# Hybrid decoder with convolution, latent and sparse attention, experts, gated linear recurrence

A Trainium2 kernel in raw Bass, and a series of changes to it. Each change is traced through the code, then its result is given.

The kernel keeps the hidden state on chip and runs a convolution layer, two mixture-of-experts blocks, a latent attention layer and then `layer2` twice, with a separate program for each engine and hand-placed semaphores between them. In `layer2`, SP fetches weight units into three slots of `ring`, and GpSimd splits each unit, except the two of each `c1`, into an upper part in slots 3 to 5 and a lower part that replaces the unit in its own slot. `sb_both` frees the `_parts` tensor before it allocates the fp32 one, so `ring_parts` and `ring` name the same bytes. TensorE multiplies the parts by `mm3` into PSUM tiles and raises `pj_done`; ScalarE moves each tile out in `land` and raises `pj_copied`, which `bank` waits for before a PSUM bank is reused. The order of all of this is the list `MAKES`, followed by eight output units for each layer.

## The inputs

The reference program's inputs, by name, type and shape:

~~~text
x: float32 [1, 256, 1024]
meta_tokens: float32 [16, 1024]
norm_mix_g: float32 [2, 1024]
norm_ffn_g: float32 [2, 1024]
conv_w_in: float32 [1, 1024, 3072]
conv_w: float32 [1, 3, 1, 1024]
conv_w_out: float32 [1, 1024, 1024]
kv_norm_g: float32 [1024]
w_dkv: float32 [1024, 320]
ckv_norm_g: float32 [256]
w_ukv: float32 [256, 2048]
w_dq: float32 [1, 1024, 384]
cq_norm_g: float32 [1, 384]
w_uq: float32 [1, 384, 1536]
w_o: float32 [1, 1024, 1024]
w_grp: float32 [2, 1024, 8]
w_exp: float32 [2, 1024, 64]
w_gate: float32 [2, 64, 1024, 256]
w_up: float32 [2, 64, 1024, 256]
w_down: float32 [2, 64, 256, 1024]
final_norm_g: float32 [1024]
pre_norm_2: float32 [2, 1024]
post_norm_2: float32 [2, 1024]
w_in_2: float32 [2, 1024, 7704]
hgrn_lb_logits_2: float32 [2, 1024]
hgrn_out_norm_2: float32 [2, 128]
cmp_pos_k_2: float32 [2, 32, 128]
cmp_w1_k_2: float32 [2, 4096, 128]
cmp_b1_k_2: float32 [2, 128]
cmp_w2_k_2: float32 [2, 128, 128]
cmp_pos_v_2: float32 [2, 32, 128]
cmp_w1_v_2: float32 [2, 4096, 128]
cmp_b1_v_2: float32 [2, 128]
cmp_w2_v_2: float32 [2, 128, 128]
w_out_2: float32 [2, 2048, 1024]
~~~

## The kernel

This version passes the check below. Parts that the changes do not touch are left out, as marked.

~~~python
from contextlib import ExitStack
import concourse.bass as bass
from concourse import mybir
F32 = mybir.dt.float32
F32R = mybir.dt.float32r
I32 = mybir.dt.int32
U32 = mybir.dt.uint32
ALU = mybir.AluOpType
ACT = mybir.ActivationFunctionType
AX = mybir.AxisListType.X
P = 128
D = 1024
DC = D // P
META = 16
SEQ = 256
T = META + SEQ
TT = 3
TP = TT * P
HEADS = 8
EPS = 1e-6
UNIT = 2048
RING = 6
PAIRS_OF_SLOTS = RING // 2
G = 8
EG = 8
NE = G * EG
QUADS = NE // 4
SLOT = 32
ROUNDS = -(-T // SLOT)
QU = 12
MLA_SCALE = 192.0 ** -0.5
NSA_SCALE = 128.0 ** -0.5
MASKED = -1e30
NCMP = 15
LEVELS = (64, 32, 16, 8, 4, 2)
CHUNK = 64
PAIRS = 2 * HEADS
LN_LEAST = 2.0 ** -63
CONV_UNITS = 16
MLA_UNITS = 12
L2_UNITS = 42
ARENA = 30440
F_F, F_Q, F_NQ, F_KS, F_KW, F_KC, F_VC, F_HZ, F_NZ = 0, 8, 16, 24, 26, 28, 30, 32, 40
SPLITS = dict(hq=1024, hf=1024, hi=1024, hz=1024, nq=1024, kc=256, vc=256, ks=256, vs=256, kw=256, vw=256, ng=24, nz=1024)
def units_2():
# ... lines 46 to 49 left out
    out = []
    for name, kind, to in (("hf", "f", F_F), ("hq", "f", F_Q), ("hi", "v", 0), ("kc", "f", F_KC), ("vc", "f", F_VC),
                           ("ks", "f", F_KS), ("kw", "f", F_KW), ("nq", "f", F_NQ), ("vs", "v", 4), ("vw", "v", 5),
                           ("nz", "f", F_NZ), ("hz", "f", F_HZ)):
        for u in range(SPLITS[name] // 256):
            out.append((first[name] + 256 * u, kind, to + u * (2 if kind == "f" else 1)))
    return out, first["ng"]
COLUMNS_2, GATE_COLUMN = units_2()
UNITS_2 = [(kind, to) for _, kind, to in COLUMNS_2]
U_HF, U_HI, U_KC, U_VC, U_KS, U_KW, U_NQ, U_VS, U_VW, U_NZ, U_HZ = 0, 8, 12, 13, 14, 15, 16, 20, 21, 22, 26
FIRST = [("unit", u) for u in range(U_KC)]
JOBS = [[("unit", U_KC), ("unit", U_VC)],
        [("unit", U_KS)],
        [("unit", U_KW), ("rot", U_KS)],
        [("c1", 0), ("unit", U_NQ), ("rot", U_KW)],
        [("c1", 1), ("unit", U_NQ + 1), ("rot", U_NQ)],
        [("c2", 0), ("c2", 1), ("unit", U_NQ + 2), ("rot", U_NQ + 1)],
        [("unit", U_NQ + 3), ("crot", 0), ("rot", U_NQ + 2)],
        [("unit", U_VS), ("rot", U_NQ + 3)],
        [("unit", U_VW)]]
BEFORE_HEADS = [("unit", U_NZ), ("unit", U_NZ + 1)]
IN_HEADS = [("unit", u) for u in range(U_NZ + 2, U_HZ + 4)]
MAKES = FIRST + [m for job in JOBS for m in job] + BEFORE_HEADS + IN_HEADS
def tiles_2():
    at, out = 0, {}
    for what, n in MAKES:
        at += 2 if what == "unit" else 1
        out[what, n] = at
    return out, at
MADE, LAYER_TILES = tiles_2()
CONST = dict(ident=128, ones=128, upper=128, iota=(ROUNDS + 1) * SLOT, rounds=ROUNDS, revidx=8, valid=3,
             mask=P, cmask=2 * NCMP, cvalid=2 * NCMP, reset=SEQ, lev=7 * P,
             cosm=T, sinm=T, rotm=P, cosn=SEQ, sinn=SEQ, rotn=32, cosc=NCMP, sinc=NCMP)
VEC = dict(mix0=8, mix1=8, ffn0=8, ffn1=8, convw=24, kvg=8, ckvg=2, cqg=3, fing=8,
           pre0=8, pre1=8, post0=8, post1=8, lbl=16, on0=1, on1=1,
           b1k0=1, b1k1=1, b1v0=1, b1v1=1, posk0=32, posk1=32, posv0=32, posv1=32,
           w2k0=128, w2k1=128, w2v0=128, w2v1=128, wng0=192, wng1=192, wr0=576, wr1=576)
def offsets(table):
    at, out = 0, {}
    for k, n in table.items():
        out[k] = (at, n)
        at += n
    return out, at
CONST_AT, CONST_N = offsets(CONST)
VEC_AT, VEC_N = offsets(VEC)
class Turns:
    def __init__(self, eng):
        self.eng, self.seen = eng, {}
    def next(self, sem, k=1):
        self.seen[sem.name] = self.seen.get(sem.name, 0) + k
        self.eng.wait_ge(sem, self.seen[sem.name])
class Chain(Turns):
    def __init__(self, eng, sem):
        super().__init__(eng)
        self.sem = sem
    def link(self, ins, sem=None):
        sem = sem or self.sem
        ins.then_inc(sem, 1)
        self.next(sem)
def build(nc, h_in, consts_in, vecs_in, dense, experts, out):
    with ExitStack() as ctx:
        def sb(name, shape, dt=F32):
            return ctx.enter_context(nc.sbuf_tensor(name, shape, dt))
        def sem(name):
            return ctx.enter_context(nc.semaphore(name))
        def sb_both(name, shape, split=None):
            with nc.sbuf_tensor(name + "_parts", split or shape, F32R) as parts:
                pass
            return sb(name, shape), parts
# ... lines 119 to 131 left out
        psum = ctx.enter_context(nc.psum_tensor("banks", [P, 8, 512], F32))
        flat = psum[:, :, :].rearrange("p b n -> p (b n)")
        def C(name):
            a, n = CONST_AT[name]
            return consts[:, a:a + n]
        def V(name, of=vecs):
            a, n = VEC_AT[name]
            return of[:, a:a + n]
        class Place:
            def __init__(self, at=0, of=None):
                self.at, self.of = at, arena if of is None else of
            def __call__(self, *shape):
# ... lines 144 to 149 left out
                if len(shape) == 2:
                    v = v.rearrange("p (a b) -> p a b", a=shape[0])
                if len(shape) == 3:
                    v = v.rearrange("p (a b c) -> p a b c", a=shape[0], b=shape[1])
                return v
        eps_set, tokens_in, const_in = sem("eps_set"), sem("tokens_in"), sem("const_in")
        landed = [sem(f"landed{s}") for s in range(RING)]
        nrm_sq, nrm_sum, nrm_root, nrm_out = (sem(n) for n in ("nrm_sq", "nrm_sum", "nrm_root", "nrm_out"))
        dve_chain, act_chain = sem("dve_chain"), sem("act_chain")
        cv_pe, cv_c, cv_y = sem("cv_pe"), sem("cv_c"), sem("cv_y")
        pr_done, pr_add = sem("pr_done"), sem("pr_add")
        MOE = ("landed0 landed1 landed2 landed3 landed4 landed5 used lg_done xr_done xr_ready dg_ready exp_done "
               "route_ready rank_done iter_ready st_ready stw_ready stw_done prep_done xs_ready sw_ready silu_done h_ready "
               "ht_done ht_ready dn_done ya_ready yd_ready cmb_done add_done").split()
        moe_sem = [{n: sem(f"m{layer}_{n}") for n in MOE} for layer in range(2)]
        ml = {n: sem(f"mla_{n}") for n in ("a_done a_copied kr_copied pj_done pj_copied krot_done kr_ready rot_done q_ready sc_done "
                                           "mx_ready e_done p_ready pt_done pt_copied pv_done o_ready").split()}
        b2 = {n: sem(f"b2_{n}") for n in (
            "lb_d lb_e pj_done pj_copied ng_done gate_ready sig_done lin_ready ln_done lv_d lv_e lv_kq lv_mm lv_at "
            "av_done o_copied osq osum oroot o_h rope_done kp_ready crope_done csc_done cs_ready ce_done "
            "sc_done mx_ready e_done p_ready pt_done pta_copied ptb_copied pv_done o_n "
            "wo_done wo_copied x_new landed0 landed1 landed2 w_hi w_ready n_new n_hi n_lo oh_hi oh_lo on_hi on_lo").split()}
        stored = sem("stored")
        a = Place()
        cv_n, cv_yt = a(DC, T), a(DC, T)
        cv_csb, cv_z, cv_t = a(2, T), a(T + 2), a(T)
        a = Place()
        mo_n, mo_row = a(DC, TP), a(TT, D)
        mo_xs, mo_st, mo_stw, mo_sw = a(DC, P), a(TT, 4, SLOT), a(TT, 4, SLOT), a(TP)
        mo_silu, mo_h, mo_ht, mo_y = a(2 * P), a(2 * P), a(2, P), a(D)
        mo_rank, mo_w, mo_a, mo_tmp = a(TT, NE), a(TT, NE), a(TT, NE), a(TT, NE)
        r8 = [a(TT, 8) for _ in range(10)]
        r1 = [a(TT) for _ in range(10)]
        r_c, r_gt, r_n = a(1), a(ROUNDS), a(1)
        a = Place()
        ml_kv, ml_q = a(DC, T), a(DC, T)
        ml_ckv, ml_ckvn, ml_cq, ml_cqn, ml_sq = a(2, T), a(2, T), a(3, T), a(3, T), a(5, T)
        ml_kr, ml_krz, ml_rt = a(T), a(2, T), a(4, T)
        ml_kn, ml_v, ml_qn = a(HEADS, T), a(TT, D), a(HEADS, T)
        ml_qr = a(HEADS // 2, T)
        ml_e, ml_pt = [a(3 * P + T), a(3 * P + T)], [a(2 * T), a(2 * T)]
        ml_st = [(a(TT), a(TT), a(TT)) for _ in range(2)]
        ml_o = a(HEADS, T)
        a = Place()
        b_at_0 = a.at
        b_n, b_p, b_v = a(DC, SEQ), a(48, SEQ), a(6, 2, SEQ)
        over = a.at
        b_g, b_k, b_b, b_ke, b_qe = (a(HEADS, SEQ) for _ in range(5))
        under = a.at
        b_at = a(PAIRS, P)
        b_lb, b_lbi, b_lbt, b_bl, n_gate = a(2, 8), a(2, 8), a(2, 8), a(8), a(2, 24)
        n_rt = a(2, SEQ)
        n_c1 = [a(2, NCMP), a(2, NCMP)]
        b_d = hT[:, :, :].rearrange("p c t -> p (c t)")[:, 0:HEADS * SEQ]
        ax = VEC_AT["wr0"][0]
        b_ax = vecs[:, ax:ax + HEADS * P].rearrange("p (h t) -> p h t", h=HEADS)
        a = Place(b_at_0, arena_parts)
        n_parts, p_parts, v_parts = a(DC, SEQ), a(48, SEQ), a(12, SEQ)
        b_ns = [p_parts[:, F_F:F_F + DC, :], n_parts]
        b_ohs = [p_parts[:, F_Q:F_Q + HEADS, :], p_parts[:, F_HZ:F_HZ + HEADS, :]]
        b_ons = [v_parts[:, 0:HEADS, :], p_parts[:, F_NZ:F_NZ + HEADS, :]]
        a = Place(over)
        n_kp = [a(32, 2, NCMP), a(32, 2, NCMP)]
        assert a.at <= over + HEADS * SEQ
        a = Place(over)
        n_kc, n_vc, n_crt = a(2, NCMP), a(2, P), a(2, NCMP)
        a = Place(over + HEADS * SEQ)
        n_e = [a(2, 3 * P) for _ in range(2)]
        n_pt = [a(2, 4 * P) for _ in range(2)]
        n_st = [(a(4), a(4), a(4)) for _ in range(2)]
        n_cs, n_cmx, n_csum = a(2, HEADS * NCMP), a(2 * HEADS), a(2 * HEADS)
        assert a.at <= over + 3 * HEADS * SEQ
        def wide(v):
            return v.rearrange("p a b -> p (a b)")
        block = ctx.enter_context(nc.Block())
        @block.sync
        def _(sp):
# ... lines 227 to 231 left out
            def load_dense(*uses):
                nonlocal n_dense
                for use in uses:
                    s = n_dense % RING
                    if free[s]:
                        sp.wait_ge(*free[s])
                    sp.dma_start(ring[:, s, :], dense[n_dense]).then_inc(landed[s], 16)
                    n_dense += 1
                    free[s] = use
            def load_experts(layer):
                m = moe_sem[layer]
                slots = [(n_dense + u) % RING for u in range(RING)]
                for u in range(RING):
                    if free[slots[u]]:
                        sp.wait_ge(*free[slots[u]])
                    sp.dma_start(ring[:, slots[u], :], experts[layer, 0, u]).then_inc(m[f"landed{u}"], 16)
                sp.wait_ge(m["iter_ready"], 1)
                last = sp.value_load(n_last[0:1, layer:layer + 1], min_val=QUADS - 1, max_val=QUADS * ROUNDS - 1)
                def load(i, u):
                    quad = i % QUADS if u < RING else (i + 1) % QUADS
                    sp.wait_ge(m["used"], i * QU + (u + 1))
                    sp.dma_start(ring[:, slots[u % RING], :], experts[layer, quad, (u + RING) % QU])\
                      .then_inc(m[f"landed{u % RING}"], 16)
                with sp.Fori(0, last) as i:
                    for u in range(QU):
# ... lines 257 to 268 left out
            def load_2(use):
                nonlocal n_2
                slot = n_2 % PAIRS_OF_SLOTS
                sp.wait_ge(*free[slot])
                sp.dma_start(ring[:, slot, :], dense[n_dense + n_2]).then_inc(b2[f"landed{slot}"], 16)
                n_2 += 1
                free[slot] = use
# ... lines 276 to 282 left out
            for c in range(0, DC, 2):
                sp.wait_ge(b2["x_new"], 2 * DC + c + 2)
                sp.dma_start(out[:, c * SEQ:(c + 2) * SEQ], wide(x2[:, c:c + 2, :])).then_inc(stored, 16)
            sp.wait_ge(stored, 16 * DC // 2)
        @block.tensor
        def _(pe):
            t = Turns(pe)
            n_unit, n_res, n_tile, n_2, n_split = 0, 0, 0, 0, 0
            def mm(o, lhsT, rhs, k, n):
                return pe.matmul(o, lhsT, rhs, start=(k == 0), stop=(k == n - 1))
            def unit(a, b):
                nonlocal n_unit
                s = n_unit % RING
                n_unit += 1
                pe.wait_ge(landed[s], 16 * ((n_unit - 1) // RING + 1))
                return ring[:, s, 0:a * b].rearrange("p (a b) -> p a b", a=a)
            def mm3(o, lhsT, rhs, k, n):
                pe.matmul(o, lhsT[0], rhs[0], start=(k == 0), stop=False)
                pe.matmul(o, lhsT[0], rhs[1], start=False, stop=False)
                return pe.matmul(o, lhsT[1], rhs[0], start=False, stop=(k == n - 1))
            def unit_2(a, b):
                nonlocal n_2
                slot, n_2 = n_2 % PAIRS_OF_SLOTS, n_2 + 1
                pe.wait_ge(b2[f"landed{slot}"], 16 * ((n_2 - 1) // PAIRS_OF_SLOTS + 1))
                return ring[:, slot, 0:a * b].rearrange("p (a b) -> p a b", a=a)
            def split_unit():
                nonlocal n_2, n_split
                slot, n_2, n_split = n_2 % PAIRS_OF_SLOTS, n_2 + 1, n_split + 1
                pe.wait_ge(b2["w_ready"], n_split)
                return [ring_parts[:, x, :].rearrange("p (a b) -> p a b", a=8) for x in (PAIRS_OF_SLOTS + slot, slot)]
            def norm_sum(sq, n, w, bank):
                for c in range(n):
                    t.next(nrm_sq)
                    m = mm(psum[:, bank, 0:w], C("ones"), sq[:, c, :], c, n)
                m.then_inc(nrm_sum, 1)
            def normed(n):
                for _ in range(n):
                    t.next(nrm_out)
                    yield
# ... lines 322 to 348 left out
            def moe(layer):
# ... lines 350 to 371 left out
                def prep(n):
                    pe.wait_ge(s["st_ready"], n)
                    for c in range(DC):
                        for i in range(TT):
                            m = mm(flat[:, c * P:c * P + P], mo_row[:, i, c * P:c * P + P], wide(mo_st[:, i]), i, TT)
                    m.then_inc(s["prep_done"], 1)
                def combine(i):
                    pe.wait_ge(s["ya_ready"], i + 1)
                    pe.wait_ge(s["yd_ready"], i + 1)
                    pe.wait_ge(s["sw_ready"], i + 1)
                    for c in range(DC):
                        pe.wait_ge(s["add_done"], i * DC + (c if c >= 2 else 1))
                        pe.matmul(psum[:, 6 + c % 2, 0:T], mo_y[:, c * P:c * P + P], mo_sw[:, 0:T],
                                  start=True, stop=True).then_inc(s["cmb_done"], 1)
# ... lines 386 to 388 left out
                with pe.Fori(0, n) as i:
                    def weights(u):
                        pe.wait_ge(s[f"landed{u % RING}"], i * 32 + 16 * (u // RING + 1))
                        return ring[:, slots[u % RING], :].rearrange("p (e n) -> p e n", e=4)
                    pe.wait_ge(s["xs_ready"], i + 1)
# ... lines 394 to 418 left out
            def mla():
# ... lines 420 to 444 left out
                def tile(n=4):
                    nonlocal n_out
                    if n_out >= n:
                        pe.wait_ge(ml["pj_copied"], n_out - n + 1)
                    n_out += 1
                    return 7 if n == 1 else (n_out - 1) % 4
# ... lines 451 to 477 left out
                def queries(h, n=4):
                    nonlocal w
                    at, of = heads[h]
                    if at == 0:
                        w = unit(3, of * P)
                    b = tile(n)
                    for k in range(3):
                        m = mm(psum[:, b, 0:T], w[:, k, at * P:at * P + P], ml_cqn[:, k, :], k, 3)
                    m.then_inc(ml["pj_done"], 1)
# ... lines 487 to 497 left out
                def scores(h):
                    if h >= 2:
                        pe.wait_ge(ml["e_done"], h - 1)
                        pe.wait_ge(ml["pj_copied"], 19 + h)
                    for i in range(TT):
                        n, keys = min(P, T - i * P), min(T, i * P + P)
# ... lines 504 to 537 left out
            def layer2(layer):
# ... lines 539 to 543 left out
                def both(views, index):
                    return [x[index] for x in views]
                def normed_2(k):
                    if fresh[k]:
                        t.next(b2["n_lo"])
                        fresh[k] = False
                def bank(only=None):
                    nonlocal n_tile
                    n_tile += 1
                    if only is None:
                        if n_tile > 4:
                            pe.wait_ge(b2["pj_copied"], n_tile - 4)
                        return (n_tile - 1 - first_tile) % 4
                    pe.wait_ge(b2["pj_copied"], n_tile - 1)
                    return only
                def tile(u, half, only=None):
# ... lines 560 to 572 left out
                def make(what, n):
                    if what == "unit":
                        tile(n, 0)
                        tile(n, 1)
                        return
                    if what == "rot":
                        pe.wait_ge(b2["pj_copied"], first_tile + MADE["unit", n])
                        src = b_p[0:32, UNITS_2[n][1]:UNITS_2[n][1] + 2, :]
                        m = mm(psum[0:32, bank(), :], C("rotn")[0:32, :], wide(src), 0, 1)
                    if what == "c1":
                        o = psum[:, bank(), 0:2 * NCMP]
                        t.next(b2["kp_ready"])
                        for part in range(2):
                            v = unit_2(16, P)
                            for k in range(16):
                                m = mm(o, v[:, k, :], wide(n_kp[n][:, 16 * part + k]), 16 * part + k, 32)
                    if what == "c2":
                        o = psum[:, bank(), :]
                        pe.wait_ge(b2["pj_copied"], first_tile + MADE["c1", n])
                        if n == 0:
                            m = mm(o[:, 0:2 * NCMP], V(f"w2k{layer}"), wide(n_c1[0]), 0, 1)
                        else:
                            for g in range(2):
                                m = mm(o[0:NCMP, g * P:g * P + P], n_c1[1][:, g, :], V(f"w2v{layer}"), 0, 1)
                    if what == "crot":
                        o = psum[0:32, bank(), 0:2 * NCMP]
                        pe.wait_ge(b2["pj_copied"], first_tile + MADE["c2", 0])
                        m = mm(o, C("rotn")[0:32, :], wide(n_kc[0:32]), 0, 1)
                    m.then_inc(b2["pj_done"], 1)
                for m in FIRST:
                    make(*m)
                wng = [x.rearrange("p (k n) -> p k n", k=8) for x in (wng_hi[:, :], V(f"wng{layer}", vecs_parts))]
                for i in range(2):
                    for k in range(8):
# ... lines 607 to 610 left out
                for job in range(9):
                    for m in JOBS[job]:
                        make(*m)
                    for part in range(2):
                        heads = range(4 * part, 4 * part + 4)
                        if job:
                            pe.wait_ge(b2["lv_at"], 18 * layer + 2 * job - (part == 0 and job < 8))
                        if job < 8:
                            t.next(b2["lv_kq"])
# ... lines 620 to 630 left out
                for h in range(HEADS):
# ... lines 632 to 635 left out
                    m = mm(flat[:, at + P:at + SEQ], v[1], b_at[:, 2 * h + 1, :], 1, 2)
                m.then_inc(b2["av_done"], 1)
                make(*BEFORE_HEADS[1])
                t.next(b2["osq"])
                for i in range(4):
                    m = mm(psum[:, 4 + i, :], C("ones"), b_d[:, i * 512:i * 512 + 512], 0, 1)
                m.then_inc(b2["osum"], 1)
                def scores(h):
                    if h >= 2:
# ... lines 645 to 652 left out
                t.next(b2["rope_done"], 6)
                pe.wait_ge(b2["pj_copied"], n_tile)
                scores(0)
                scores(1)
                t.next(b2["crope_done"])
                t.next(b2["oroot"])
                for i in range(2):
                    for h in range(HEADS):
                        at = (i * HEADS + h) * NCMP
                        m = mm(psum[:, 6, at:at + NCMP], b_p[:, F_NQ + h, i * P:i * P + P], n_kc[:, h // 4, :], 0, 1)
                m.then_inc(b2["csc_done"], 1)
                def part_out(u, half, source, b):
                    nonlocal w
                    if half == 0:
                        w = split_unit()
                    for k in range(8):
                        if source and u == half == 0:
                            t.next(b2["on_lo"])
                        m = mm3(psum[:, b, 0:SEQ], both(w, (slice(None), k, slice(half * P, half * P + P))),
                                both((b_ohs, b_ons)[source], (slice(None), k, slice(None))), 8 * source + k, 16)
                    m.then_inc(b2["wo_done"], 1)
                def beside(h, half):
                    if h < len(IN_HEADS):
                        tile(IN_HEADS[h][1], half, 7)
                    elif half:
                        if h == len(IN_HEADS):
                            t.next(b2["oh_lo"], 4)
                        u = h - len(IN_HEADS)
                        part_out(u, 0, 0, 2 * u)
                        part_out(u, 1, 0, 2 * u + 1)
# ... lines 683 to 710 left out
                for u in range(2, 4):
                    if u == 3:
                        t.next(b2["o_n"], HEADS)
                        pe.wait_ge(b2["pj_copied"], n_tile)
                    part_out(u, 0, 0, 2 * u)
                    part_out(u, 1, 0, 2 * u + 1)
                for u in range(4):
                    part_out(u, 0, 1, 2 * u)
                    part_out(u, 1, 1, 2 * u + 1)
                pe.wait_ge(b2["wo_copied"], DC * layer + 1)
                norm_sum(b_qe, DC, SEQ, 0)
            conv()
# ... lines 723 to 729 left out
        def _(act):
            t = Chain(act, act_chain)
            def square(o, i):
                act.activation(o, i, ACT.Square).then_inc(nrm_sq, 1)
            def norm_root(n, w, bank):
                t.next(nrm_sum)
                act.activation(root[:, 0:w], psum[:, bank, 0:w], ACT.Sqrt, scale=1.0 / n, bias=eps[:, :]).then_inc(nrm_root, 1)
            def copy(o, i):
                return act.activation(o, i, ACT.Copy)
            def conv():
# ... lines 740 to 744 left out
                for j in range(4):
                    for half in range(2):
                        act.wait_ge(cv_pe, 6 * j + 3 + half)
                        copy(cv_csb[:, half, :], psum[:, 3 * half + 1, 0:T]).then_inc(cv_c, 1)
            def moe(layer):
                s = moe_sem[layer]
# ... lines 751 to 761 left out
                def tokens(n):
                    act.wait_ge(s["prep_done"], n)
                    copy(wide(mo_xs), flat[:, 0:D]).then_inc(s["xs_ready"], 1)
                tokens(1)
                act.wait_ge(s["iter_ready"], 1)
                n = act.value_load(n_iter[0:1, layer:layer + 1], min_val=QUADS, max_val=QUADS * ROUNDS)
                with act.Fori(0, n) as i:
# ... lines 769 to 771 left out
                    act.wait_ge(s["stw_done"], i + 2)
                    copy(mo_sw[:, :], psum[:, 2, 0:TP]).then_inc(s["sw_ready"], 1)
                    act.wait_ge(s["used"], i * QU + 10)
                    copy(mo_y[:, 0:512], psum[:, 4, :]).then_inc(s["ya_ready"], 1)
                for c in range(DC):
                    act.wait_ge(s["add_done"], n * DC + (c + 2))
# ... lines 778 to 781 left out
            def mla():
# ... lines 783 to 787 left out
                t.next(ml["a_done"])
                copy(ml_kr[:, :], psum[:, 2, 0:T]).then_inc(ml["kr_copied"], 1)
                copy(ml_cq[:, 2, :], psum[:, 3, 0:T]).then_inc(ml["a_copied"], 1)
                act.wait_ge(nrm_out, 4 * DC)
                norm_root(256, T, 7)
# ... lines 793 to 804 left out
                def copy_next(only=None):
                    nonlocal n_out
                    o, rows, w = to[n_out]
                    t.next(ml["pj_done"])
                    copy(o, psum[0:rows, n_out % 4 if only is None else only, 0:w]).then_inc(ml["pj_copied"], 1)
                    n_out += 1
                def exps(h):
                    _, least, total = ml_st[h % 2]
                    t.next(ml["mx_ready"])
                    for i in range(TT):
                        n, keys = min(P, T - i * P), min(T, i * P + P)
                        b, at, to_ = 2 * (h % 2) + i // 2, (0, P, 0)[i], (0, P, 3 * P)[i]
                        m = act.activation(ml_e[h % 2][0:n, to_:to_ + keys], psum[0:n, b, at:at + keys], ACT.Exp,
                                           scale=MLA_SCALE, bias=least[0:n, i:i + 1], accum_out=total[0:n, i:i + 1])
                    m.then_inc(ml["e_done"], 1)
# ... lines 820 to 824 left out
                exps(0)
                exps(1)
                for h in range(HEADS):
                    t.next(ml["pt_done"])
                    pt, b = ml_pt[h % 2], 4 + h % 2
                    copy(pt[:, 0:2 * T - P], psum[:, b, 0:2 * T - P]).then_inc(ml["pt_copied"], 1)
                    n = T - 2 * P
                    copy(pt[0:n, 2 * T - P:2 * T - P + n], psum[0:n, b, 2 * T - P:2 * T - P + n]).then_inc(ml["pt_copied"], 1)
                    if h + 3 < HEADS:
                        copy_next(7)
                    if h + 2 < HEADS:
                        exps(h + 2)
                    t.next(ml["pv_done"])
                    copy(ml_o[:, h, :], psum[:, 6, 0:T]).then_inc(ml["o_ready"], 1)
            n_tile = 0
            def land(what, n, layer, halves=(0, 1), only=None):
                nonlocal n_tile
                for half in halves if what == "unit" else (0,):
                    b = (n_tile - LAYER_TILES * layer) % 4 if only is None else only
                    t.next(b2["pj_done"])
                    n_tile += 1
                    if what == "unit":
                        kind, to = UNITS_2[n]
                        o = b_v[:, to, half, :] if kind == "v" else (b_ke if n < U_HF + 4 else b_p)[:, to + half, :]
                        m = act.activation(o, psum[:, b, 0:SEQ], ACT.Silu if n >= U_NZ else ACT.Copy)
                    if what == "rot":
                        if n != U_KS:
                            t.next(b2["rope_done"])
                        m = copy(wide(n_rt[0:32]), psum[0:32, b, :])
                    if what == "c1":
                        m = act.activation(wide(n_c1[n]), psum[:, b, 0:2 * NCMP], ACT.Silu, bias=V(f"b1{'kv'[n]}{layer}"))
                    if what == "c2":
                        if n == 0:
                            m = copy(wide(n_kc), psum[:, b, 0:2 * NCMP])
                        else:
                            m = copy(wide(n_vc[0:NCMP]), psum[0:NCMP, b, 0:2 * P])
                    if what == "crot":
                        m = copy(wide(n_crt[0:32]), psum[0:32, b, 0:2 * NCMP])
                    m.then_inc(b2["pj_copied"], 1)
            def layer2(layer):
                for c in range(DC):
                    t.next(b2["x_new"])
                    square(b_qe[:, c, :], x2[:, c, :])
                norm_root(D, SEQ, 7)
                for c in range(DC):
                    t.next(b2["n_new"])
                    copy(b_ns[0][:, c, :], b_n[:, c, :]).then_inc(b2["n_hi"], 1)
                for m in FIRST[:4]:
                    land(*m, layer)
                t.next(b2["lin_ready"])
                f = wide(b_ke)
                act.wait_ge(b2["pj_copied"], LAYER_TILES * layer + 8)
                act.activation(wide(b_g), f, ACT.Sigmoid)
                act.activation(wide(b_k), f, ACT.Sigmoid, scale=-1.0).then_inc(b2["sig_done"], 1)
                for m in FIRST[4:8]:
                    land(*m, layer)
                t.next(b2["lin_ready"])
                act.activation(wide(b_g), wide(b_g), ACT.Ln).then_inc(b2["ln_done"], 1)
                for m in FIRST[8:]:
# ... lines 884 to 899 left out
                t.next(b2["av_done"])
                copy(wide(b_ke), flat[:, 2048:4096]).then_inc(b2["o_copied"], 1)
                land(*BEFORE_HEADS[1], layer)
                t.next(b2["osum"])
                t.link(act.activation(wide(b_qe), flat[:, 2048:4096], ACT.Ln, scale=1.0 / P, bias=eps[:, :]))
                act.activation(wide(b_qe), wide(b_qe), ACT.Exp, scale=-0.5).then_inc(b2["oroot"], 1)
                def exps(h):
                    _, least, total = n_st[h % 2]
                    t.next(b2["mx_ready"])
                    for br in range(2):
                        for i, at, n in ((0, 0, P), (1, P, SEQ)):
                            c = 2 * br + i
                            m = act.activation(n_e[h % 2][:, br, at:at + n], psum[:, 2 * (h % 2) + br, at:at + n], ACT.Exp,
                                               scale=NSA_SCALE, bias=least[:, c:c + 1], accum_out=total[:, c:c + 1])
                    m.then_inc(b2["e_done"], 1)
                exps(0)
                t.next(b2["cs_ready"])
                act.activation(wide(n_cs), wide(n_cs), ACT.Exp).then_inc(b2["ce_done"], 1)
                exps(1)
                for h in range(HEADS):
                    pt = n_pt[h % 2]
                    if h < len(IN_HEADS):
                        land(*IN_HEADS[h], layer, halves=(0,), only=7)
                    t.next(b2["pt_done"])
                    copy(pt[:, 0, 0:3 * P], psum[:, 4, 0:3 * P]).then_inc(b2["pta_copied"], 1)
                    copy(pt[0:NCMP, 0, 3 * P:4 * P], psum[0:NCMP, 4, 3 * P:4 * P]).then_inc(b2["pta_copied"], 1)
                    if h + 2 < HEADS:
                        exps(h + 2)
                    if h < len(IN_HEADS):
                        land(*IN_HEADS[h], layer, halves=(1,), only=7)
                    if 3 <= h < 7:
                        t.next(b2["o_h"])
                        at = slice(2 * (h - 3), 2 * (h - 3) + 2)
                        copy(b_ohs[0][:, at, :], b_p[:, F_HZ + at.start:F_HZ + at.stop, :]).then_inc(b2["oh_hi"], 1)
                    t.next(b2["o_n"])
                    copy(b_ons[0][:, h, :], b_p[:, F_NZ + h, :]).then_inc(b2["on_hi"], 1)
                for c in range(DC):
                    act.wait_ge(b2["wo_done"], 16 * layer + DC + c + 1)
                    square(b_qe[:, c, :], psum[:, c, 0:SEQ])
                    copy(b_p[:, c, :], psum[:, c, 0:SEQ]).then_inc(b2["wo_copied"], 1)
                norm_root(D, SEQ, 0)
            conv()
            moe(0)
            mla()
            moe(1)
            norm_root(D, SEQ, 0)
            t.next(b2["lb_d"])
            act.activation(wide(b_lbt), wide(b_lbt), ACT.Exp).then_inc(b2["lb_e"], 1)
            layer2(0)
            layer2(1)
        @block.gpsimd
        def _(gp):
            t = Turns(gp)
            n_2 = 0
            def lower(lo, whole, hi):
                return gp.tensor_tensor(lo, whole, hi, ALU.subtract)
            def split_unit():
                nonlocal n_2
                slot, n_2 = n_2 % PAIRS_OF_SLOTS, n_2 + 1
                gp.wait_ge(b2[f"landed{slot}"], 16 * ((n_2 - 1) // PAIRS_OF_SLOTS + 1))
                whole, hi = ring[:, slot, :], ring_parts[:, PAIRS_OF_SLOTS + slot, :]
                gp.tensor_copy(hi, whole).then_inc(b2["w_hi"], 1)
                t.next(b2["w_hi"])
                lower(ring_parts[:, slot, :], whole, hi).then_inc(b2["w_ready"], 1)
            def layer2(layer):
                nonlocal n_2
                t.next(b2["x_new"], DC if layer else 1)
                gates, hi = V(f"wng{layer}"), wng_hi[:, :]
                gp.tensor_copy(hi, gates).then_inc(b2["w_hi"], 1)
                t.next(b2["w_hi"])
                lower(V(f"wng{layer}", vecs_parts), gates, hi)
                units = 0
                for what, n in MAKES:
                    if what == "c1":
                        n_2 += 2
                    if what == "unit" and n < U_NZ + 4:
                        split_unit()
                        units += 1
                        if units == 2:
                            for c in range(DC):
                                t.next(b2["n_hi"])
                                lower(b_ns[1][:, c, :], b_n[:, c, :], b_ns[0][:, c, :]).then_inc(b2["n_lo"], 1)
                for h in range(HEADS):
                    if 3 <= h < 7:
                        t.next(b2["oh_hi"])
                        at = slice(2 * (h - 3), 2 * (h - 3) + 2)
                        lower(b_ohs[1][:, at, :], b_p[:, F_HZ + at.start:F_HZ + at.stop, :], b_ohs[0][:, at, :])\
                            .then_inc(b2["oh_lo"], 1)
                    split_unit()
                    t.next(b2["on_hi"])
                    lower(b_ons[1][:, h, :], b_p[:, F_NZ + h, :], b_ons[0][:, h, :]).then_inc(b2["on_lo"], 1)
                for _ in range(4):
                    split_unit()
# ... lines 993 to 996 left out
        def _(v):
            t = Chain(v, dve_chain)
            def norm(x, n, w, outs):
                t.next(nrm_root)
                t.link(v.reciprocal(root[:, 0:w], root[:, 0:w]))
                for o, gain, signal in outs:
                    for c in range(n):
                        v.scalar_tensor_tensor(o[:, c, 0:w], x[:, c, :], gain[:, c:c + 1], root[:, 0:w], ALU.mult, ALU.mult)\
                         .then_inc(signal, 1)
                    t.next(signal, n)
            def tt(o, a, b, op, sem=None):
                t.link(v.tensor_tensor(o, a, b, op), sem)
            def ts(o, a, s1, op1, s2=None, op2=None, sem=None):
                t.link(v.tensor_scalar(o, a, s1, s2, op1, op2) if op2 else v.tensor_scalar(o, a, s1, None, op1), sem)
            def stt(o, a, s, b, op1, op2, sem=None):
                t.link(v.scalar_tensor_tensor(o, a, s, b, op1, op2), sem)
            def red(o, a, op, sem=None):
                t.link(v.tensor_reduce(o, a, AX, op), sem)
            def rep(a, n):
                return a.unsqueeze(len(a.shape)).to_broadcast([*a.shape, n])
            def rep_mid(a, n):
                return a.unsqueeze(1).to_broadcast([a.shape[0], n, a.shape[1]])
            def residual():
                for c in range(DC):
                    t.next(pr_done)
                    tt(hT[:, c, :], hT[:, c, :], psum[:, 6 + c % 2, 0:T], ALU.add, pr_add)
# ... lines 1023 to 1040 left out
            def moe(layer):
# ... lines 1042 to 1047 left out
                def first(oh, hit, i):
                    tt(r8[9], hit, revidx, ALU.mult)
                    red(r1[i], r8[9], ALU.max)
                    tt(oh, r8[9], rep(r1[i], 8), ALU.is_equal)
# ... lines 1052 to 1105 left out
                def slots(quad4, base):
                    which = rep(mo_rank[:, :, bass.ds(quad4, 4)], SLOT)
                    place = C("iota")[:, bass.ds(base, SLOT)]
                    place = place.unsqueeze(1).unsqueeze(1).to_broadcast([P, TT, 4, SLOT])
                    v.tensor_tensor(mo_st, which, place, ALU.is_equal).then_inc(s["st_ready"], 1)
                def add(i, c):
                    v.wait_ge(s["cmb_done"], i * DC + c + 1)
                    v.tensor_tensor(hT[:, c, :], hT[:, c, :], psum[:, 6 + c % 2, 0:T], ALU.add).then_inc(s["add_done"], 1)
# ... lines 1114 to 1136 left out
                v.wait_ge(s["add_done"], n * DC + (DC + 1))
            def rope(x, rot, cos, sin, tmp, sem=None):
                tt(tmp, rot, sin, ALU.mult)
                tt(x, x, cos, ALU.mult)
                tt(x, x, tmp, ALU.add, sem)
# ... lines 1142 to 1155 left out
                def maxima(h):
                    mx, least, _ = ml_st[h % 2]
                    t.next(ml["sc_done"])
                    for i in range(TT):
                        n, keys = min(P, T - i * P), min(T, i * P + P)
                        b, at = 2 * (h % 2) + i // 2, (0, P, 0)[i]
                        m = v.tensor_reduce(mx[0:n, i:i + 1], psum[0:n, b, at:at + keys], AX, ALU.max)
                    t.link(m)
                    ts(least, mx, -MLA_SCALE, ALU.mult, sem=ml["mx_ready"])
# ... lines 1165 to 1190 left out
            def layer2(layer):
                made = LAYER_TILES * layer
                def landed_by(what, n):
                    v.wait_ge(b2["pj_copied"], made + MADE[what, n])
                norm(x2, DC, SEQ, [(b_n, V(f"pre{layer}"), b2["n_new"])])
                t.link(v.memset(wide(b_at), 0.0), b2["lin_ready"])
# ... lines 1197 to 1241 left out
                def rope_unit(u):
                    landed_by("rot", u)
                    x = b_p[0:32, UNITS_2[u][1]:UNITS_2[u][1] + 2, :]
                    rope(x, n_rt[0:32], rep_mid(C("cosn")[0:32, :], 2), rep_mid(C("sinn")[0:32, :], 2), n_rt[0:32], b2["rope_done"])
# ... lines 1246 to 1312 left out
                def output(h):
                    t.next(b2["pv_done"])
                    tile = b_p[:, F_NZ + h, :]
                    landed_by("unit", U_NZ + h // 2)
                    tt(tile, tile, psum[:, 6, 0:SEQ], ALU.mult, b2["o_n"])
                for h in range(HEADS):
# ... lines 1319 to 1331 left out
                    v.tensor_copy(pt[:, 1, 0:3 * P], psum[:, 5, 0:3 * P]).then_inc(b2["ptb_copied"], 1)
                    v.tensor_copy(pt[0:NCMP, 1, 3 * P:4 * P], psum[0:NCMP, 5, 3 * P:4 * P]).then_inc(b2["ptb_copied"], 1)
                    if h + 2 < HEADS:
                        maxima(h + 2)
# ... lines 1336 to 1344 left out
                for c in range(DC):
                    t.next(dve_chain)
                    v.tensor_tensor(x2[:, c, :], x2[:, c, :], y[:, c, :], ALU.add).then_inc(b2["x_new"], 1)
                t.next(b2["x_new"], DC)
            flat_tmp = wide(mo_tmp)
# ... lines 1350 to 1357 left out
def constants():
# ... lines 1359 to 1377 left out
    def rotation(half, heads=1):
        m = np.zeros((P, 2 * half * heads))
        for h in range(heads):
            at = np.arange(half) + 2 * half * h
            m[at + half, at] = -1
            m[at, at + half] = 1
        return m
    def tables(theta, dim, at, heads=1):
        inv = f(theta) ** (-np.arange(0, dim, 2, dtype=f) / f(dim))
        ang = (at.astype(f)[None, :] * inv[:, None]).astype(f)
        rows = np.zeros((2, P, len(at)))
        rows[0, :dim * heads] = np.tile(np.cos(ang.astype(np.float64)), (2 * heads, 1))
        rows[1, :dim * heads] = np.tile(np.sin(ang.astype(np.float64)), (2 * heads, 1))
        return rows
# ... lines 1392 to 1399 left out
    def columns(a):
        return a.reshape(-1, P).T
    def rows(a):
        return a.reshape(-1, P, a.shape[-1]).transpose(1, 0, 2).reshape(P, -1)
    def unit(a):
        a = rows(a)
        return np.pad(a, ((0, 0), (0, UNIT - a.shape[1])))
# ... lines 1407 to 1448 left out
def kernel(**inputs):
# ... lines 1450 to 1454 left out
    args = [nc.dram_tensor(k, a.shape, mybir.dt.from_np(a.dtype), kind="ExternalInput").ap() for k, a in arrays.items()]
    out = nc.dram_tensor("out_0", (P, DC * SEQ), F32, kind="ExternalOutput").ap()
# ... lines 1457 to 1460 left out
~~~

## The check

Each version is built for the chip and then run in the instruction-level simulator with its race detector on. The run must end, and the outputs must be finite and agree with the reference within bounds. A version can fail by a data race (a PSUM bank conflict among them), a semaphore race, a deadlock, NaN or inf, wrong values, a read of memory that it has not written, or a refusal by the build. The simulator fills memory that was never written with NaN and refuses most reads of bytes that still belong to an earlier tile.

## Change 1, to the kernel above

~~~diff
--- before.py
+++ after.py
@@ -77,6 +77,13 @@
         out[what, n] = at
     return out, at
 MADE, LAYER_TILES = tiles_2()
+def splits_2(layer):
+    out, at = [], layer * L2_UNITS
+    for what, _ in MAKES:
+        if what == "unit":
+            out.append(at)
+        at += {"unit": 1, "c1": 2}.get(what, 0)
+    return out + [at + u for u in range(8)]
 CONST = dict(ident=128, ones=128, upper=128, iota=(ROUNDS + 1) * SLOT, rounds=ROUNDS, revidx=8, valid=3,
              mask=P, cmask=2 * NCMP, cvalid=2 * NCMP, reset=SEQ, lev=7 * P,
              cosm=T, sinm=T, rotm=P, cosn=SEQ, sinn=SEQ, rotn=32, cosc=NCMP, sinc=NCMP)
@@ -168,7 +175,7 @@
             "lb_d lb_e pj_done pj_copied ng_done gate_ready sig_done lin_ready ln_done lv_d lv_e lv_kq lv_mm lv_at "
             "av_done o_copied osq osum oroot o_h rope_done kp_ready crope_done csc_done cs_ready ce_done "
             "sc_done mx_ready e_done p_ready pt_done pta_copied ptb_copied pv_done o_n "
-            "wo_done wo_copied x_new landed0 landed1 landed2 w_hi w_ready n_new n_hi n_lo oh_hi oh_lo on_hi on_lo").split()}
+            "wo_done wo_copied x_new landed0 landed1 landed2 g_hi w_hi w_ready n_new n_hi n_lo oh_hi oh_lo on_hi on_lo").split()}
         stored = sem("stored")
         a = Place()
         cv_n, cv_yt = a(DC, T), a(DC, T)
@@ -837,8 +844,17 @@
                     t.next(ml["pv_done"])
                     copy(ml_o[:, h, :], psum[:, 6, 0:T]).then_inc(ml["o_ready"], 1)
             n_tile = 0
+            split_order = [n for layer in range(2) for n in splits_2(layer)]
+            def upper():
+                if split_order:
+                    n = split_order.pop(0)
+                    slot = n % PAIRS_OF_SLOTS
+                    act.wait_ge(b2[f"landed{slot}"], 16 * (n // PAIRS_OF_SLOTS + 1))
+                    copy(ring_parts[:, PAIRS_OF_SLOTS + slot, :], ring[:, slot, :]).then_inc(b2["w_hi"], 1)
             def land(what, n, layer, halves=(0, 1), only=None):
                 nonlocal n_tile
+                if what == "unit" and 0 in halves:
+                    upper()
                 for half in halves if what == "unit" else (0,):
                     b = (n_tile - LAYER_TILES * layer) % 4 if only is None else only
                     t.next(b2["pj_done"])
@@ -865,6 +881,9 @@
                 for c in range(DC):
                     t.next(b2["x_new"])
                     square(b_qe[:, c, :], x2[:, c, :])
+                if layer == 0:
+                    upper()
+                    upper()
                 norm_root(D, SEQ, 7)
                 for c in range(DC):
                     t.next(b2["n_new"])
@@ -927,13 +946,19 @@
                         exps(h + 2)
                     if h < len(IN_HEADS):
                         land(*IN_HEADS[h], layer, halves=(1,), only=7)
+                    if h >= len(IN_HEADS):
+                        upper()
                     if 3 <= h < 7:
                         t.next(b2["o_h"])
                         at = slice(2 * (h - 3), 2 * (h - 3) + 2)
                         copy(b_ohs[0][:, at, :], b_p[:, F_HZ + at.start:F_HZ + at.stop, :]).then_inc(b2["oh_hi"], 1)
                     t.next(b2["o_n"])
                     copy(b_ons[0][:, h, :], b_p[:, F_NZ + h, :]).then_inc(b2["on_hi"], 1)
+                upper()
+                upper()
                 for c in range(DC):
+                    if c % 2 == 0:
+                        upper()
                     act.wait_ge(b2["wo_done"], 16 * layer + DC + c + 1)
                     square(b_qe[:, c, :], psum[:, c, 0:SEQ])
                     copy(b_p[:, c, :], psum[:, c, 0:SEQ]).then_inc(b2["wo_copied"], 1)
@@ -956,17 +981,15 @@
             def split_unit():
                 nonlocal n_2
                 slot, n_2 = n_2 % PAIRS_OF_SLOTS, n_2 + 1
-                gp.wait_ge(b2[f"landed{slot}"], 16 * ((n_2 - 1) // PAIRS_OF_SLOTS + 1))
-                whole, hi = ring[:, slot, :], ring_parts[:, PAIRS_OF_SLOTS + slot, :]
-                gp.tensor_copy(hi, whole).then_inc(b2["w_hi"], 1)
                 t.next(b2["w_hi"])
-                lower(ring_parts[:, slot, :], whole, hi).then_inc(b2["w_ready"], 1)
+                lower(ring_parts[:, slot, :], ring[:, slot, :], ring_parts[:, PAIRS_OF_SLOTS + slot, :])\
+                    .then_inc(b2["w_ready"], 1)
             def layer2(layer):
                 nonlocal n_2
                 t.next(b2["x_new"], DC if layer else 1)
                 gates, hi = V(f"wng{layer}"), wng_hi[:, :]
-                gp.tensor_copy(hi, gates).then_inc(b2["w_hi"], 1)
-                t.next(b2["w_hi"])
+                gp.tensor_copy(hi, gates).then_inc(b2["g_hi"], 1)
+                t.next(b2["g_hi"])
                 lower(V(f"wng{layer}", vecs_parts), gates, hi)
                 units = 0
                 for what, n in MAKES:
~~~

The change moves the copy of each weight unit's upper part from GpSimd to ScalarE, issued two split units ahead by `upper` inside `land`, and gives the gate copy its own semaphore `g_hi`. Two things are to be checked: whether every `landed` wait in `upper` can be met without a tile that ScalarE has yet to copy, and whether each `w_hi` count reached by GpSimd stands for its own unit.

`land` calls `upper()` before its `t.next(b2["pj_done"])`, and `split_order` steps by split units. Fetches 0 to 15 are units 0 to `U_KW`; `("c1", 0)` takes 16 and 17, unit `U_NQ` 18, `("c1", 1)` 19 and 20, unit `U_NQ + 1` 21. Two split units past `U_KW` is therefore fetch 21, six fetches ahead in a ring of three slots.

When ScalarE enters the landing of `U_KW` in layer 0, it has copied the 30 tiles of units 0 to 14. It now waits for `landed0` at 128. Slot 0 holds fetch 18, and `load_2` refills it only after `free[slot]`, the use of unit `U_NQ`. TensorE makes that unit as tiles 35 and 36, behind the rotation (33) and `c1` (34), and `bank` asks `pj_copied` for 35 - 4 = 31. The 31st copy is the first half of `U_KW`, behind ScalarE's own wait. The circle is closed.

On `w_hi`, only `upper` increments it, in GpSimd's order of 38 units a layer, so each count stands for its unit. The kernel still stops at fetch 21.

Verdict: it deadlocks.

Result: the version deadlocked.

~~~text
DeadlockException: Deadlock detected!
simulate(): machine quiescent with 67 timeline(s) still parked — deadlock:
  core 0 I-10734: parked on DeviceAcquire { device: Engine { engine: Activation, component: WAIT_STAGE }, role: OTHER, parts: DeviceParts { mask: 65535, mode: 0 } }
  core 0 I-3050: parked on DeviceAcquire { device: Engine { engine: PE, component: WAIT_STAGE }, role: OTHER, parts: DeviceParts { mask: 65535, mode: 0 } }
  core 0 I-3050: parked on SemWait { wait: SyncWait { sync_type: semaphore, id: 200, ant_name: Some("b2_pj_copied"), wait_mode: sem_ge_imm, wait_value: Some(31), wait_reg: None }, receive_overhead_ns: 29 }
  core 0 I-3051: parked on DeviceAcquire { device: Engine { engine: PE, component: WAIT_STAGE }, role: OTHER, parts: DeviceParts { mask: 65535, mode: 0 } }
[cut]
~~~

## Change 2, to the kernel above

~~~diff
--- before.py
+++ after.py
@@ -77,6 +77,16 @@
         out[what, n] = at
     return out, at
 MADE, LAYER_TILES = tiles_2()
+def fetched_2():
+    at, out = 0, {}
+    for what, n in MAKES:
+        at += {"unit": 1, "c1": 2}.get(what, 0)
+        out[what, n] = at
+    return out, at
+FETCHED, LAST_FETCHED = fetched_2()
+def splits_2(layer):
+    at = layer * L2_UNITS
+    return [at + FETCHED[m] - 1 for m in MAKES if m[0] == "unit"] + [at + LAST_FETCHED + u for u in range(8)]
 CONST = dict(ident=128, ones=128, upper=128, iota=(ROUNDS + 1) * SLOT, rounds=ROUNDS, revidx=8, valid=3,
              mask=P, cmask=2 * NCMP, cvalid=2 * NCMP, reset=SEQ, lev=7 * P,
              cosm=T, sinm=T, rotm=P, cosn=SEQ, sinn=SEQ, rotn=32, cosc=NCMP, sinc=NCMP)
@@ -168,7 +178,7 @@
             "lb_d lb_e pj_done pj_copied ng_done gate_ready sig_done lin_ready ln_done lv_d lv_e lv_kq lv_mm lv_at "
             "av_done o_copied osq osum oroot o_h rope_done kp_ready crope_done csc_done cs_ready ce_done "
             "sc_done mx_ready e_done p_ready pt_done pta_copied ptb_copied pv_done o_n "
-            "wo_done wo_copied x_new landed0 landed1 landed2 w_hi w_ready n_new n_hi n_lo oh_hi oh_lo on_hi on_lo").split()}
+            "wo_done wo_copied x_new landed0 landed1 landed2 g_hi w_hi w_ready n_new n_hi n_lo oh_hi oh_lo on_hi on_lo").split()}
         stored = sem("stored")
         a = Place()
         cv_n, cv_yt = a(DC, T), a(DC, T)
@@ -837,8 +847,17 @@
                     t.next(ml["pv_done"])
                     copy(ml_o[:, h, :], psum[:, 6, 0:T]).then_inc(ml["o_ready"], 1)
             n_tile = 0
+            to_split = [n for layer in range(2) for n in splits_2(layer)]
+            def upper(last):
+                while to_split and to_split[0] <= last:
+                    n = to_split.pop(0)
+                    slot = n % PAIRS_OF_SLOTS
+                    act.wait_ge(b2[f"landed{slot}"], 16 * (n // PAIRS_OF_SLOTS + 1))
+                    copy(ring_parts[:, PAIRS_OF_SLOTS + slot, :], ring[:, slot, :]).then_inc(b2["w_hi"], 1)
             def land(what, n, layer, halves=(0, 1), only=None):
                 nonlocal n_tile
+                if what in ("unit", "c1") and 0 in halves:
+                    upper(L2_UNITS * layer + FETCHED[what, n] + 1)
                 for half in halves if what == "unit" else (0,):
                     b = (n_tile - LAYER_TILES * layer) % 4 if only is None else only
                     t.next(b2["pj_done"])
@@ -865,6 +884,8 @@
                 for c in range(DC):
                     t.next(b2["x_new"])
                     square(b_qe[:, c, :], x2[:, c, :])
+                if layer == 0:
+                    upper(1)
                 norm_root(D, SEQ, 7)
                 for c in range(DC):
                     t.next(b2["n_new"])
@@ -927,13 +948,18 @@
                         exps(h + 2)
                     if h < len(IN_HEADS):
                         land(*IN_HEADS[h], layer, halves=(1,), only=7)
+                    if h >= len(IN_HEADS):
+                        upper(L2_UNITS * layer + LAST_FETCHED + h - len(IN_HEADS) + 2)
                     if 3 <= h < 7:
                         t.next(b2["o_h"])
                         at = slice(2 * (h - 3), 2 * (h - 3) + 2)
                         copy(b_ohs[0][:, at, :], b_p[:, F_HZ + at.start:F_HZ + at.stop, :]).then_inc(b2["oh_hi"], 1)
                     t.next(b2["o_n"])
                     copy(b_ons[0][:, h, :], b_p[:, F_NZ + h, :]).then_inc(b2["on_hi"], 1)
+                upper(L2_UNITS * layer + LAST_FETCHED + 4)
+                upper(L2_UNITS * layer + LAST_FETCHED + 5)
                 for c in range(DC):
+                    upper(L2_UNITS * layer + LAST_FETCHED + 6 + c // 2)
                     act.wait_ge(b2["wo_done"], 16 * layer + DC + c + 1)
                     square(b_qe[:, c, :], psum[:, c, 0:SEQ])
                     copy(b_p[:, c, :], psum[:, c, 0:SEQ]).then_inc(b2["wo_copied"], 1)
~~~

The change adds to ScalarE a function `upper` that copies the upper part of each weight unit into `ring_parts` and increments `w_hi`, and leaves GpSimd's `split_unit` as it is. Two things are to be checked: whether all writes and reads of an upper slot of `ring_parts` are ordered across engines, and whether each `w_hi` count GpSimd waits for stands for the copy it needs.

`sb_both` closes the `_parts` tensor before allocating the fp32 one, so `ring_parts[:, slot, :]` and `ring[:, slot, :]` are the same bytes, and `lower(ring_parts[:, slot, :], whole, hi)` replaces a unit in place. For unit 0, `upper(1)` on ScalarE reads `ring[:, 0, :]` and writes `ring_parts[:, 3, :]`. GpSimd's `split_unit` writes the same upper slot and then overwrites slot 0. ScalarE's copy waits for `landed0` at 16, as GpSimd's does, and for no signal that follows GpSimd's `lower`.

GpSimd's `lower` waits for `w_hi` at 2. The gate copy still gives the first count, since `g_hi` is declared and not used, and GpSimd's own copy of unit 0 gives the second. The count is met without any copy by ScalarE, so `lower` may write slot 0 before or during ScalarE's read of `ring[:, 0, :]`. That is a race, and on a chip ScalarE could copy the remainder in place of the weight.

The same ScalarE instruction's write to `ring_parts[:, 3, :]` is also unordered with GpSimd's copy; an instruction reads its input first.

Verdict: it fails with a data race.

Result: the version failed with a data race.

~~~text
RaceCondition: Single-core race (core 0)
READ(ring) without proper synchronization with prior op WRITE(ring_parts) which is Pool instruction #9, but this READ is only synchronized with Pool instructions through #4.
Prior Instruction I-8454 :  PL TensorTensor wait:S[b2_w_hi]>=2 out=[dt.float32r@ring_parts_set:[[12288, 128], [1, 2048]]] in=[dt.float32@ring_set:[[12288, 128], [1, 2048]], dt.float32r@ring_parts_set+6144:[[12288, 128], [1, 2048]]] op=AluOpType.subtract  update:S[b2_w_ready]++1
Current Instruction I-7558 : ACT Activation wait:S[b2_landed0]>=16 out=[dt.float32r@ring_parts_set+6144:[[12288, 128], [1, 2048]]] in=[dt.float32@ring_set:[[12288, 128], [1, 2048]], 0, 1, 0] func=ActivationFunctionType.Copy  update:S[b2_w_hi]++1
~~~

## Change 3, to the kernel above

~~~diff
--- before.py
+++ after.py
@@ -77,6 +77,16 @@
         out[what, n] = at
     return out, at
 MADE, LAYER_TILES = tiles_2()
+def fetched_2():
+    at, out = 0, {}
+    for what, n in MAKES:
+        at += {"unit": 1, "c1": 2}.get(what, 0)
+        out[what, n] = at
+    return out, at
+FETCHED, LAST_FETCHED = fetched_2()
+def splits_2(layer):
+    at = layer * L2_UNITS
+    return [at + FETCHED[m] - 1 for m in MAKES if m[0] == "unit"] + [at + LAST_FETCHED + u for u in range(8)]
 CONST = dict(ident=128, ones=128, upper=128, iota=(ROUNDS + 1) * SLOT, rounds=ROUNDS, revidx=8, valid=3,
              mask=P, cmask=2 * NCMP, cvalid=2 * NCMP, reset=SEQ, lev=7 * P,
              cosm=T, sinm=T, rotm=P, cosn=SEQ, sinn=SEQ, rotn=32, cosc=NCMP, sinc=NCMP)
@@ -168,7 +178,7 @@
             "lb_d lb_e pj_done pj_copied ng_done gate_ready sig_done lin_ready ln_done lv_d lv_e lv_kq lv_mm lv_at "
             "av_done o_copied osq osum oroot o_h rope_done kp_ready crope_done csc_done cs_ready ce_done "
             "sc_done mx_ready e_done p_ready pt_done pta_copied ptb_copied pv_done o_n "
-            "wo_done wo_copied x_new landed0 landed1 landed2 w_hi w_ready n_new n_hi n_lo oh_hi oh_lo on_hi on_lo").split()}
+            "wo_done wo_copied x_new landed0 landed1 landed2 g_hi w_hi w_ready n_new n_hi n_lo oh_hi oh_lo on_hi on_lo").split()}
         stored = sem("stored")
         a = Place()
         cv_n, cv_yt = a(DC, T), a(DC, T)
@@ -837,8 +847,17 @@
                     t.next(ml["pv_done"])
                     copy(ml_o[:, h, :], psum[:, 6, 0:T]).then_inc(ml["o_ready"], 1)
             n_tile = 0
+            to_split = [n for layer in range(2) for n in splits_2(layer)]
+            def upper(last):
+                while to_split and to_split[0] <= last:
+                    n = to_split.pop(0)
+                    slot = n % PAIRS_OF_SLOTS
+                    act.wait_ge(b2[f"landed{slot}"], 16 * (n // PAIRS_OF_SLOTS + 1))
+                    copy(ring_parts[:, PAIRS_OF_SLOTS + slot, :], ring[:, slot, :]).then_inc(b2["w_hi"], 1)
             def land(what, n, layer, halves=(0, 1), only=None):
                 nonlocal n_tile
+                if what in ("unit", "c1") and 0 in halves:
+                    upper(L2_UNITS * layer + FETCHED[what, n] + 1)
                 for half in halves if what == "unit" else (0,):
                     b = (n_tile - LAYER_TILES * layer) % 4 if only is None else only
                     t.next(b2["pj_done"])
@@ -865,6 +884,8 @@
                 for c in range(DC):
                     t.next(b2["x_new"])
                     square(b_qe[:, c, :], x2[:, c, :])
+                if layer == 0:
+                    upper(1)
                 norm_root(D, SEQ, 7)
                 for c in range(DC):
                     t.next(b2["n_new"])
@@ -927,13 +948,18 @@
                         exps(h + 2)
                     if h < len(IN_HEADS):
                         land(*IN_HEADS[h], layer, halves=(1,), only=7)
+                    if h >= len(IN_HEADS):
+                        upper(L2_UNITS * layer + LAST_FETCHED + h - len(IN_HEADS) + 2)
                     if 3 <= h < 7:
                         t.next(b2["o_h"])
                         at = slice(2 * (h - 3), 2 * (h - 3) + 2)
                         copy(b_ohs[0][:, at, :], b_p[:, F_HZ + at.start:F_HZ + at.stop, :]).then_inc(b2["oh_hi"], 1)
                     t.next(b2["o_n"])
                     copy(b_ons[0][:, h, :], b_p[:, F_NZ + h, :]).then_inc(b2["on_hi"], 1)
+                upper(L2_UNITS * layer + LAST_FETCHED + 4)
+                upper(L2_UNITS * layer + LAST_FETCHED + 5)
                 for c in range(DC):
+                    upper(L2_UNITS * layer + LAST_FETCHED + 6 + c // 2)
                     act.wait_ge(b2["wo_done"], 16 * layer + DC + c + 1)
                     square(b_qe[:, c, :], psum[:, c, 0:SEQ])
                     copy(b_p[:, c, :], psum[:, c, 0:SEQ]).then_inc(b2["wo_copied"], 1)
@@ -956,17 +982,15 @@
             def split_unit():
                 nonlocal n_2
                 slot, n_2 = n_2 % PAIRS_OF_SLOTS, n_2 + 1
-                gp.wait_ge(b2[f"landed{slot}"], 16 * ((n_2 - 1) // PAIRS_OF_SLOTS + 1))
-                whole, hi = ring[:, slot, :], ring_parts[:, PAIRS_OF_SLOTS + slot, :]
-                gp.tensor_copy(hi, whole).then_inc(b2["w_hi"], 1)
                 t.next(b2["w_hi"])
-                lower(ring_parts[:, slot, :], whole, hi).then_inc(b2["w_ready"], 1)
+                lower(ring_parts[:, slot, :], ring[:, slot, :], ring_parts[:, PAIRS_OF_SLOTS + slot, :])\
+                    .then_inc(b2["w_ready"], 1)
             def layer2(layer):
                 nonlocal n_2
                 t.next(b2["x_new"], DC if layer else 1)
                 gates, hi = V(f"wng{layer}"), wng_hi[:, :]
-                gp.tensor_copy(hi, gates).then_inc(b2["w_hi"], 1)
-                t.next(b2["w_hi"])
+                gp.tensor_copy(hi, gates).then_inc(b2["g_hi"], 1)
+                t.next(b2["g_hi"])
                 lower(V(f"wng{layer}", vecs_parts), gates, hi)
                 units = 0
                 for what, n in MAKES:
~~~

The change moves each weight unit's upper-part copy from GpSimd to ScalarE, issued by `upper` up to a bound counted in fetched units, and gives the gate copy the semaphore `g_hi`. Two things are to be checked: whether each `landed` wait in `upper` needs only slots freed without a later ScalarE step, and whether ScalarE's copies follow the unit order in which GpSimd counts `w_hi`.

In a landing, `upper` runs before `pj_done` is awaited, and its bound is two past the make's final fetch. Fetch f reuses the slot of f - 3, so, past unit 0 of a layer, the furthest wait needs the fetch just before that final one: an earlier make, or the first half of the same `c1`. For those products `bank` asks `n_tile - 4` copies, or `n_tile - 1` where bank 7 is named, all already made. Landing `U_KW` (fetch 15) has bound 17 and adds nothing; 18 follows at `("c1", 0)`, 21 and 22 at `("c1", 1)`. Fetches 36 to 40 reuse the slots of 33 to 37: 33 has been landed, and the products of 34 to 37 wait for `oh_lo`, `o_n` and `pj_copied` counts that need no later ScalarE step. At c = 2, 4 and 6, fetches 41, 42 and 43 reuse slots of 38, 39 and 40, whose two `wo_done` counts ScalarE has already awaited. Each unit's copy is issued at or before the preceding make's landing.

`to_split` lists 30 units and 8 output units per layer in fetch order. GpSimd calls `split_unit` 26 + 8 + 4 = 38 times, skipping two fetches per `c1`. ScalarE alone increments `w_hi`, since gates use `g_hi`, so wait n follows copy n. That also orders `lower`'s in-place write after ScalarE's read, while `landed` implies TensorE's release of the slot; slots 3 to 5 are first written after `x_new`, as GpSimd's copies were.

Verdict: it passes the check.

Result: the version passed the check.
